# Kernel tail: final output transposes split between the Scalar and Vector engines, stores moved to the sync queue, last post-norm batched, PE kept busy

A Trainium2 kernel in raw Bass, reviewed for correctness before it was run.

## The reference

~~~python
import jax, jax.numpy as jnp
from jax import lax
import numpy as np
D_MODEL = 1024
BATCH = 1
SEQ = 256
DEPTH = 2
DEC_BATCH = 8
DEC_SEQ = 16
PAST_LEN = 512
CHUNK = 64
Q_BLOCK = 128
HEAD_DIM = 64
H_SB = 6
H_FOX = 6
H_DSA = 6
MIX_W = 6 * 64
IDX_HEADS = 4
IDX_DIM = 64
TOPK_MAX = 256
N_BRANCH = 3
D_FF = 2816
ROPE_THETA = 10000.0
EPS = 1e-6
FFN_RES = 0.5
N_MOD = 9
N_NORM = 6
SPLIT_SIZES = (3 * MIX_W, 3 * MIX_W, H_FOX, 3 * MIX_W, IDX_HEADS * IDX_DIM, IDX_DIM, IDX_HEADS, N_BRANCH * D_MODEL)
N_IN = 9 * MIX_W + H_FOX + IDX_HEADS * IDX_DIM + IDX_DIM + IDX_HEADS + N_BRANCH * D_MODEL
kernel_name = 'hybrid_streaming_sb_fox_dsa_step'
def rmsnorm(x, g):
    xf = x.astype(jnp.float32)
    y = xf * lax.rsqrt(jnp.mean(xf * xf, axis=-1, keepdims=True) + EPS)
    return (y * g.astype(jnp.float32)).astype(x.dtype)
def rotary(x, pos):
    half = x.shape[-1] // 2
    inv_freq = ROPE_THETA ** (-jnp.arange(half, dtype=jnp.float32) / half)
    ang = pos.astype(jnp.float32)[:, None] * inv_freq[None, :]
    cos = jnp.cos(ang)[None, :, None, :]
    sin = jnp.sin(ang)[None, :, None, :]
    xf = x.astype(jnp.float32)
    x1, x2 = xf[..., :half], xf[..., half:]
    return jnp.concatenate([x1 * cos - x2 * sin, x1 * sin + x2 * cos], axis=-1).astype(x.dtype)
def block_map(fn, q_args, q_pos):
    tq = q_pos.shape[0]
    qb = min(Q_BLOCK, tq)
    nb = tq // qb
    def split(a):
        return jnp.moveaxis(a.reshape(a.shape[0], nb, qb, *a.shape[2:]), 1, 0)
    xs = tuple(split(a) for a in q_args) + (q_pos.reshape(nb, qb),)
    out = lax.map(lambda args: fn(*args), xs)
    out = jnp.moveaxis(out, 0, 1)
    return out.reshape(out.shape[0], tq, *out.shape[3:])
def stick_breaking_attention(q, k, v, q_pos, k_pos):
    scale = HEAD_DIM ** -0.5
    def block(qb_, qp):
        z = jnp.einsum('bqhd,bkhd->bhqk', qb_, k).astype(jnp.float32) * scale
        mask = k_pos[None, :] < qp[:, None]
        log_keep = jnp.where(mask, jax.nn.log_sigmoid(-z), 0.0)
        suffix = lax.cumsum(log_keep, axis=3, reverse=True) - log_keep
        a = jnp.where(mask, jnp.exp(jax.nn.log_sigmoid(z) + suffix), 0.0)
        return jnp.einsum('bhqk,bkhd->bqhd', a.astype(v.dtype), v)
    return block_map(block, (q,), q_pos)
def forgetting_attention(q, k, v, g_q, g_k, q_pos, k_pos):
    scale = HEAD_DIM ** -0.5
    g_kt = jnp.swapaxes(g_k, 1, 2)
    def block(qb_, gq, qp):
        s = jnp.einsum('bqhd,bkhd->bhqk', qb_, k).astype(jnp.float32) * scale
        s = s + g_kt[:, :, None, :] - jnp.swapaxes(gq, 1, 2)[:, :, :, None]
        mask = k_pos[None, :] <= qp[:, None]
        p = jax.nn.softmax(jnp.where(mask, s, -jnp.inf), axis=-1)
        return jnp.einsum('bhqk,bkhd->bqhd', p.astype(v.dtype), v)
    return block_map(block, (q, g_q), q_pos)
def dsa_attention(q, k, v, q_idx, w_idx, k_idx, q_pos, k_pos):
    scale = HEAD_DIM ** -0.5
    topk = min(TOPK_MAX, k.shape[1] // 4)
    def block(qb_, qib, wib, qp):
        isc = jnp.einsum('bqhd,bkd->bqhk', qib, k_idx).astype(jnp.float32) * (IDX_DIM ** -0.5)
        isc = jnp.einsum('bqhk,bqh->bqk', jax.nn.relu(isc), wib.astype(jnp.float32)) * (IDX_HEADS ** -0.5)
        allowed = (k_pos[None, :] // CHUNK) <= (qp[:, None] // CHUNK)
        isc = jnp.where(allowed[None], isc, -jnp.inf)
        vals, idx = lax.top_k(isc, topk)
        valid = vals > -jnp.inf
        k_sel = jax.vmap(lambda kb, ib: kb[ib])(k, idx)
        v_sel = jax.vmap(lambda vb, ib: vb[ib])(v, idx)
        s = jnp.einsum('bqhd,bqkhd->bhqk', qb_, k_sel).astype(jnp.float32) * scale
        p = jax.nn.softmax(jnp.where(valid[:, None], s, -jnp.inf), axis=-1)
        return jnp.einsum('bhqk,bqkhd->bqhd', p.astype(v.dtype), v_sel)
    return block_map(block, (q, q_idx, w_idx), q_pos)
def swiglu(h, w_up, w_down):
    g, u = jnp.split(h @ w_up, 2, axis=-1)
    return (jax.nn.silu(g) * u) @ w_down
def token_mixing(h, pos, past, w_in, b_forget, w_branch, w_out):
    b, t, _ = h.shape
    offs = np.cumsum(SPLIT_SIZES)[:-1].tolist()
    qkv_sb, qkv_fox, f_logit, qkv_dsa, q_idx, k_idx, w_idx, gate_logit = jnp.split(h @ w_in, offs, axis=-1)
    q_sb, k_sb, v_sb = (a.reshape(b, t, H_SB, HEAD_DIM) for a in jnp.split(qkv_sb, 3, axis=-1))
    q_fox, k_fox, v_fox = (a.reshape(b, t, H_FOX, HEAD_DIM) for a in jnp.split(qkv_fox, 3, axis=-1))
    q_dsa, k_dsa, v_dsa = (a.reshape(b, t, H_DSA, HEAD_DIM) for a in jnp.split(qkv_dsa, 3, axis=-1))
    log_f = jax.nn.log_sigmoid(f_logit + b_forget)
    q_dsa = rotary(q_dsa, pos)
    k_dsa = rotary(k_dsa, pos)
    q_idx = rotary(q_idx.reshape(b, t, IDX_HEADS, IDX_DIM), pos)
    k_idx = rotary(k_idx[:, :, None, :], pos)[:, :, 0, :]
    new = (k_sb, v_sb, k_fox, v_fox, log_f, k_dsa, v_dsa, k_idx)
    if past is None:
        full = new
        k_pos = pos
    else:
        full = tuple(jnp.concatenate([p_, n_], axis=1) for p_, n_ in zip(past, new))
        k_pos = jnp.concatenate([jnp.arange(past[0].shape[1], dtype=jnp.int32), pos])
    ks_sb, vs_sb, ks_fox, vs_fox, lf_all, ks_dsa, vs_dsa, ks_idx = full
    lf = lf_all.astype(jnp.float32)
    g_all = lax.cumsum(lf, axis=1, reverse=True) - lf
    o_sb = stick_breaking_attention(q_sb, ks_sb, vs_sb, pos, k_pos)
    o_fox = forgetting_attention(q_fox, ks_fox, vs_fox, g_all[:, -t:], g_all, pos, k_pos)
    o_dsa = dsa_attention(q_dsa, ks_dsa, vs_dsa, q_idx, w_idx, ks_idx, pos, k_pos)
    y = jnp.stack([o.reshape(b, t, MIX_W) for o in (o_sb, o_fox, o_dsa)], axis=2)
    y = jnp.einsum('btnc,ncd->btnd', y, w_branch)
    gates = jax.nn.sigmoid(gate_logit.reshape(b, t, N_BRANCH, D_MODEL))
    merged = jnp.sum(gates * y, axis=2)
    return merged @ w_out, new
def trunk(x, c, pos, caches, norm_g, w_ada, b_ada, ffn_w_in, ffn_w_out, w_in, b_forget, w_branch, w_out):
    layer_states = []
    for l in range(DEPTH):
        mod = (jax.nn.silu(c) @ w_ada[l] + b_ada[l]).reshape(c.shape[0], N_MOD, D_MODEL)[:, :, None, :]
        h = rmsnorm(x, norm_g[l, 0]) * (1.0 + mod[:, 1]) + mod[:, 0]
        x = x + FFN_RES * mod[:, 2] * rmsnorm(swiglu(h, ffn_w_in[l, 0], ffn_w_out[l, 0]), norm_g[l, 1])
        h = rmsnorm(x, norm_g[l, 2]) * (1.0 + mod[:, 4]) + mod[:, 3]
        past = None if caches is None else tuple(a[l] for a in caches)
        h, st = token_mixing(h, pos, past, w_in[l], b_forget[l], w_branch[l], w_out[l])
        x = x + mod[:, 5] * rmsnorm(h, norm_g[l, 3])
        h = rmsnorm(x, norm_g[l, 4]) * (1.0 + mod[:, 7]) + mod[:, 6]
        x = x + FFN_RES * mod[:, 8] * rmsnorm(swiglu(h, ffn_w_in[l, 1], ffn_w_out[l, 1]), norm_g[l, 5])
        layer_states.append(st)
    states = tuple(jnp.stack(s, axis=0) for s in zip(*layer_states))
    return x, states
def setup_inputs(seed: int = 0) -> dict:
    key = jax.random.key(seed)
    ks = jax.random.split(key, 21)
    def nrm(k, shape):
        return jax.random.normal(k, shape, dtype=jnp.float32)
    kv_sb = (DEPTH, DEC_BATCH, PAST_LEN, H_SB, HEAD_DIM)
    kv_fox = (DEPTH, DEC_BATCH, PAST_LEN, H_FOX, HEAD_DIM)
    kv_dsa = (DEPTH, DEC_BATCH, PAST_LEN, H_DSA, HEAD_DIM)
    return {
        'x_prompt': nrm(ks[0], (BATCH, SEQ, D_MODEL)),
        'x_sample': nrm(ks[1], (DEC_BATCH, DEC_SEQ, D_MODEL)),
        'cache_sb_k': nrm(ks[2], kv_sb),
        'cache_sb_v': nrm(ks[3], kv_sb),
        'cache_fox_k': nrm(ks[4], kv_fox),
        'cache_fox_v': nrm(ks[5], kv_fox),
        'cache_fox_logf': jax.nn.log_sigmoid(1.0 + 0.5 * nrm(ks[6], (DEPTH, DEC_BATCH, PAST_LEN, H_FOX))),
        'cache_dsa_k': nrm(ks[7], kv_dsa),
        'cache_dsa_v': nrm(ks[8], kv_dsa),
        'cache_dsa_kidx': nrm(ks[9], (DEPTH, DEC_BATCH, PAST_LEN, IDX_DIM)),
        'c_prompt': nrm(ks[10], (BATCH, D_MODEL)),
        'c_sample': nrm(ks[11], (DEC_BATCH, D_MODEL)),
        'norm_g': 1.0 + 0.05 * nrm(ks[12], (DEPTH, N_NORM, D_MODEL)),
        'w_ada': nrm(ks[13], (DEPTH, D_MODEL, N_MOD * D_MODEL)) * (0.5 * D_MODEL ** -0.5),
        'b_ada': 0.02 * nrm(ks[14], (DEPTH, N_MOD * D_MODEL)),
        'ffn_w_in': nrm(ks[15], (DEPTH, 2, D_MODEL, 2 * D_FF)) * D_MODEL ** -0.5,
        'ffn_w_out': nrm(ks[16], (DEPTH, 2, D_FF, D_MODEL)) * D_FF ** -0.5,
        'w_in': nrm(ks[17], (DEPTH, D_MODEL, N_IN)) * D_MODEL ** -0.5,
        'b_forget': 1.0 + 0.1 * nrm(ks[18], (DEPTH, H_FOX)),
        'w_branch': nrm(ks[19], (DEPTH, N_BRANCH, MIX_W, D_MODEL)) * MIX_W ** -0.5,
        'w_out': nrm(ks[20], (DEPTH, D_MODEL, D_MODEL)) * D_MODEL ** -0.5,
    }
def reference(x_prompt, x_sample, cache_sb_k, cache_sb_v, cache_fox_k, cache_fox_v, cache_fox_logf,
              cache_dsa_k, cache_dsa_v, cache_dsa_kidx, c_prompt, c_sample,
              norm_g, w_ada, b_ada, ffn_w_in, ffn_w_out, w_in, b_forget, w_branch, w_out):
    pos_p = jnp.arange(x_prompt.shape[1], dtype=jnp.int32)
    pos_s = cache_sb_k.shape[2] + jnp.arange(x_sample.shape[1], dtype=jnp.int32)
    y_prompt, st_p = trunk(x_prompt, c_prompt, pos_p, None,
                           norm_g, w_ada, b_ada, ffn_w_in, ffn_w_out, w_in, b_forget, w_branch, w_out)
    caches = (cache_sb_k, cache_sb_v, cache_fox_k, cache_fox_v, cache_fox_logf,
              cache_dsa_k, cache_dsa_v, cache_dsa_kidx)
    y_sample, st_s = trunk(x_sample, c_sample, pos_s, caches,
                           norm_g, w_ada, b_ada, ffn_w_in, ffn_w_out, w_in, b_forget, w_branch, w_out)
    sb_k_p, sb_v_p, fox_k_p, fox_v_p, fox_logf_p, dsa_k_p, dsa_v_p, dsa_kidx_p = st_p
    sb_k_s, sb_v_s, fox_k_s, fox_v_s, fox_logf_s, dsa_k_s, dsa_v_s, dsa_kidx_s = st_s
    return (y_prompt, y_sample,
            sb_k_p, sb_v_p, fox_k_p, fox_v_p, fox_logf_p, dsa_k_p, dsa_v_p, dsa_kidx_p,
            sb_k_s, sb_v_s, fox_k_s, fox_v_s, fox_logf_s, dsa_k_s, dsa_v_s, dsa_kidx_s)
_drawn_inputs = setup_inputs
def setup_inputs(seed=0):
    import zlib
    import numpy as np
    out = dict(_drawn_inputs(seed))
    spreads = {}
    factors = {}
    for name, (base, spread) in spreads.items():
        noise = np.random.default_rng([zlib.crc32(name.encode()), seed]).standard_normal(out[name].shape)
        drawn = base * np.exp(spread * noise) if base else spread * noise
        out[name] = __import__('jax').numpy.asarray(drawn.astype(out[name].dtype))
    for name, factor in factors.items():
        out[name] = (out[name] * factor).astype(out[name].dtype)
    return out
~~~

## The kernel before

This version passed the check below.

Parts that the change does not touch are left out, as marked.

~~~python
import concourse.bass as bass
from concourse import mybir
from contextlib import ExitStack, contextmanager
ALU = mybir.AluOpType
ACT = mybir.ActivationFunctionType
AXX = mybir.AxisListType.X
F32 = mybir.dt.float32
BF16 = mybir.dt.bfloat16
P = 128
D = 1024
KD = D // P
NPROMPT = 256
NB = 8
NT = 16
NSAMPLE = NB * NT
T = NPROMPT + NSAMPLE
TT = T // P
DEPTH = 2
PAST = 512
KEYS = PAST + NT
PC = PAST // P
NH = 6
HD = 64
NPAIR = NH // 2
MIX = NH * HD
NBR = 3
SB, FOX, DSA = range(NBR)
IH = 4
FF = 2816
NFF = FF // P
NC = 9
NMOD = 9
EPS = 1e-6
SCALE = HD ** -0.5
TOPK_P = NPROMPT // 4
TOPK_S = KEYS // 4
NEG = -1e30
OUT = -2.0 ** 100
TAKEN = -3e38
COL_QKV = [0, 3 * MIX, 6 * MIX + NH]
COL_F = 6 * MIX
COL_IDX = 9 * MIX + NH
NIDX = IH * HD + HD + IH
COL_GATE = COL_IDX + NIDX
GATE_FIRST = [0, 1, 2]
GATE_INDEX = [3, 4, 5]
GATE_SCORE = [6, 7]
GATE_PROMPT = [[8, 9, 10], [11, 12], [13], [14], [15], [16]]
GATE_FIRST_UNIT = 17
PT_BANK = (5, 6, 4)
GATE_UNIT = {u: (18 + i // 2, i % 2) for i, u in enumerate((0, 1, 3, 4, 6, 7, 9, 10, 12, 13, 15, 16))}
ROUND_P = {0: 2, 2: 3, 3: 3}
ROUND_S = {0: 1, 1: 2, 3: 2, 4: 2, 6: 2, 7: 3, 9: 3, 10: 2}
GATE_HALVES = len(GATE_UNIT) // 2
PROBS_ACT = True
N_IN, N_OUT, N_PROJ, N_GATE, N_BRANCH, N_WOUT = 11, 8, 10, 8, 4, 2
N_ADA, N_ADA_FIRST = 18, 4
PAIRS = NFF
PLAIN, AHEAD = 2, 2
PLAIN_BANK = (4, 1)
SEVENS = PAIRS - PLAIN
KF = NFF // 2
SLAB = [(0, 6), (6, 5)]
SEVEN_OUT = 3
ADA_PAIR = {(0, 0): (4, 7, 10, 13, 16, 19), (0, 1): (5, 9, 13, 17), (1, 0): (4, 7, 10, 13, 16, 19), (1, 1): ()}
ADA_BASE = {(0, 0): N_ADA_FIRST, (0, 1): N_ADA, (1, 0): N_ADA + N_ADA_FIRST, (1, 1): 2 * N_ADA}
ADA_TILE, ADA_UNIT = (4, 8), range(6)
N_ADA_PROJ = len(ADA_TILE) + len(ADA_UNIT)
COEF_NORM, COEF_GAIN = (4, 5, 6, 7, 8, 9), (5, 6, 6, 8, 9, 9)
R_IN = [0, 0]
R_OUT = [R_IN[0] + N_IN - 1, 0]
R_PROJ = R_OUT[0] + N_OUT
R_GATE = R_PROJ + N_PROJ
R_BRANCH = R_GATE + N_GATE - 1
R_WOUT = R_BRANCH + N_BRANCH
R_IN[1] = R_WOUT + N_WOUT
R_OUT[1] = R_IN[1] + N_IN - 1
RINGS = R_OUT[1] + N_OUT
PROJ = [6, 7, 9, 8, 0, 1, 2, 3, 4, 5]
PLAIN_PROJ = 3
SEVEN_PROJ = N_PROJ - PLAIN_PROJ
PROJ_ORDER = [(0, 0), (1, 0), (0, 1), (0, 2), (1, 1), (1, 2), (2, 0), (2, 1), (2, 2)]
PTILES = len(PROJ_ORDER)
OUT_ORDER = [(0, 0), (0, 1), (1, 0), (2, 0), (1, 1), (2, 1)]
HALF = T // 2
GROUP = [slice(0, HALF), slice(HALF, T)]
PROMPT_PART = [slice(0, HALF), slice(HALF, NPROMPT)]
UNIT = 4
NU = NB * NPAIR // UNIT
NSTEP = NU * NBR
NCACHE = NB * NBR
KBUF, VBUF = 3, 4
# ... lines 93 to 114 left out
def program(nc, t):
    with ExitStack() as ctx:
        def sb(name, width):
            return ctx.enter_context(nc.sbuf_tensor(name, [P, width], F32))
        def sem(name):
            return ctx.enter_context(nc.semaphore(name))
        X = sb("X", KD * T)[:, :].rearrange("p (k t) -> p k t", k=KD)
        HR = sb("H", KD * T)
        H = HR[:, :].rearrange("p (k t) -> p k t", k=KD)
        BIG = sb("BIG", 24 * T)
        QR = sb("QR", 12960)
        RING = sb("RING", 2 * 4096)
        QKTR = sb("QKT", NBR * 2 * NPAIR * NPROMPT)
        QKT = QKTR[:, :].rearrange("p (r i a t) -> p r i a t", r=NBR, i=2, a=NPAIR)
        QBLKR = sb("QBLK", NBR * NPAIR * NB * 32)
        QBLK = QBLKR[:, :].rearrange(
            "p (r a b c) -> p r a b c", r=NBR, a=NPAIR, b=NB)
        OTR = sb("OT", NBR * NPAIR * T)
        OT = OTR[:, :].rearrange("p (g t) -> p g t", t=T)
        MOD = [sb(f"MOD{l}", NMOD * KD * NC)[:, :].rearrange("p (m c) -> p m c", c=NC) for l in range(DEPTH)]
        BG = [sb(f"BG{l}", 120) for l in range(DEPTH)]
        MASKR = sb("MASKS", 3 * 2 * NPROMPT)
        MASKS = MASKR[:, :].rearrange("p (r q k) -> p r q k", r=3, q=2)
        IDENT = sb("IDENT", P)
        ONES = sb("ONES", P)
        EPSC = sb("EPSC", 1)
        ROPE = sb("ROPE", TT * 2 * 32)[:, :].rearrange("p (t s d) -> p t s d", t=TT, s=2)
        ZERO = sb("ZERO", KEYS)
        OWN = sb("OWN", P + UNIT * NT)
        OWN_HEAD, OWN_ROW = OWN[:, 0:P], OWN[:, P:P + UNIT * NT]
        MSB = sb("MSB", NT)
        ROWS = sb("ROWS", 2 * NT)
        MFOX = sb("MFOX", NT)
        NORM = sb("NORM", 2 * T)
        RSTD, VAR = NORM[:, 0:T], NORM[:, T:2 * T]
        CT = sb("CT", KD * 32)[:, :].rearrange("p (k c) -> p k c", c=32)
        AR = sb("AR", P)
        DMBR = sb("DMB", KEYS)
        DMB = DMBR[:, 0:2 * NPROMPT].rearrange("p (q k) -> p q k", q=2)
        ST = sb("ST", 64)
        LF = sb("LF", 3 * TT * NH)[:, :].rearrange("p (s t h) -> p s t h", s=3, t=TT)
        BF = sb("BF", DEPTH * NH)
        FREG = sb("FREG", TT * 8)[:, :].rearrange("p (t h) -> p t h", t=TT)
# ... lines 158 to 161 left out
        HID = big(0, NFF * T).rearrange("p (j t) -> p j t", t=T)
        G = big(0, 24 * T).rearrange("p (j t) -> p j t", t=T)
        Y = qr(0, KD * T).rearrange("p (k t) -> p k t", t=T)
        SQ = OTR[:, 0:KD * T].rearrange("p (k t) -> p k t", t=T)
        MG = qr(6144, KD * T).rearrange("p (k t) -> p k t", t=T)
        MGT = qr(9216, T)
        FE = [qr(7680, T), qr(12288, T)]
        FT = qr(6144 + 2 * T, 2 * T).rearrange("p (j t) -> p j t", t=T)
        GU = qr(0, 4 * T).rearrange("p (s c) -> p s c", s=2)
# ... lines 171 to 173 left out
        SW = qr(3072, 6 * 512).rearrange("p (s v k c) -> p s v k c", s=2, v=3, k=KD // 2)
        SO = [[qr(3072 + 1536 * i, 768), qr(3840 + 1536 * i, 768), qr(6144 + 768 * i, 768)] for i in range(2)]
        TO = [QKTR[:, 0:KF * HALF], QBLKR[:, 0:KF * HALF], QKTR[:, KF * HALF:2 * KF * HALF], HR[:, 0:KF * HALF]]
        TO = [x.rearrange("p (k t) -> p k t", t=HALF) for x in TO]
        P1O, U2O, U43O = HR[:, 2112:2304], HR[:, 2304:2496], HR[:, 2496:2880]
        TH = OTR[:, 0:4 * 768].rearrange("p (v k t) -> p v k t", v=4, k=KD // 2)
        ADA = qr(8192, KD * 512).rearrange("p (k w) -> p k w", w=512)
        ADAP = big(5120, KD * 512).rearrange("p (k w) -> p k w", w=512)
        ADA_FIRST = [RING[:, 0:4096], RING[:, 4096:8192], qr(8192, 4096), big(4096, 4096)]
        ADA_FIRST = [a.rearrange("p (k w) -> p k w", w=512) for a in ADA_FIRST]
        BGR = [big(8192 + i * P, P) for i in range(DEPTH)]
        XIN = QKTR[:, 0:KD * 512].rearrange("p (k w) -> p k w", w=512)
        XGATE = QKTR[:, 0:KD * MIX].rearrange("p (k w) -> p k w", w=MIX)
        YOUT = qr(6144, 3072)
        QK = qr(0, NBR * TT * 2 * MIX).rearrange("p (r t c) -> p r t c", r=NBR, t=TT)
        VT = qr(6912, NBR * TT * MIX).rearrange("p (r t c) -> p r t c", r=NBR, t=TT)
        QX = 10368
        GS, GX, LFC = qr(QX, KEYS), qr(QX + KEYS, KEYS), qr(QX + 2 * KEYS, PC * 48)
        RT = QKTR[:, 3072:4608]
        P1P, U2P, U43P = qr(QX + 1248, HALF), qr(QX + 1248 + HALF, HALF), qr(QX + 1248 + T, T)
        TP = [x.rearrange("p (v k c) -> p v k c", v=4, k=KD // 2) for x in (big(1152, 3072), QKTR[:, 0:3072])]
        SH = [RING[:, 4096 * (v // 2) + 3072 + 512 * (v % 2):4096 * (v // 2) + 3584 + 512 * (v % 2)] for v in range(3)]
        SH = [x.rearrange("p (k c) -> p k c", c=P) for x in SH + [RING[:, 7680:8192]]]
        QI2 = qr(QX + 2080, IH * P).rearrange("p (h c) -> p h c", h=IH)
        RL, ISC = qr(QX, 1024), qr(QX + 1024, NPROMPT)
        WK = [RSTD[:, 0:P], VAR[:, 0:NPROMPT]]
        KNT = [RING[:, 3072:4096], RING[:, 7168:8192]]
        KNT = [KNT[r // 2][:, (r % 2) * MIX:(r % 2 + 1) * MIX].rearrange("p (g t) -> p g t", t=NT) for r in range(NBR)]
        WKS = RING[:, 7168 + MIX:7168 + MIX + KEYS]
        M8 = ST[:, 56:64]
        IDX = OTR[:, 0:TT * NIDX].rearrange("p (t c) -> p t c", t=TT)
        o = TT * NIDX
        KI2 = OTR[:, o:o + TT * P].rearrange("p (t c) -> p t c", t=TT); o += TT * P
        KIC = OTR[:, o:o + PC * NB * HD].rearrange("p (c w) -> p c w", c=PC); o += PC * NB * HD
        assert o <= NBR * NPAIR * T
        o = 0
        KIT = qr(o, 4 * KEYS).rearrange("p (b k) -> p b k", b=4); o += 4 * KEYS
        QIP = qr(o, IH * P).rearrange("p (h i c) -> p h i c", h=IH, i=4); o += IH * P
        QIT = qr(o, 2 * NPROMPT).rearrange("p (a t) -> p a t", a=2); o += 2 * NPROMPT
        KITP = qr(o, NPROMPT); o += NPROMPT
        assert o <= 6912
        EP, LP = (qr(i * 1536, 1536).rearrange("p (h k) -> p h k", h=NH) for i in (1, 2))
        ZP = [[qr(o, 768).rearrange("p (h k) -> p h k", h=NPAIR) for o in zs] for zs in ((0, 768), (6144, QX + 1536))]
        PTP = qr(3 * 1536, 1536).rearrange("p (h k q) -> p h k q", h=NH, k=2)
        GB = qr(QX, 1536).rearrange("p (h k) -> p h k", h=NH)
        KC = QKTR[:, 0:KBUF * PC * MIX].rearrange("p (s c w) -> p s c w", s=KBUF, c=PC)
        KT = [qr(i * 4608, UNIT * KEYS).rearrange("p (i k) -> p i k", i=UNIT) for i in range(2)]
        VC = [qr(o, PC * MIX).rearrange("p (c w) -> p c w", c=PC) for o in (3072, 10368, 6720, 8256)]
        VN = [qr(2112, MIX), qr(2496, MIX), qr(9792, MIX), MASKR[:, 2 * KEYS:2 * KEYS + MIX]]
        ES = [qr(11904 + i * KEYS, KEYS) for i in range(2)]
        ZS = DMBR[:, :]
        BX = [MASKR[:, i * KEYS:(i + 1) * KEYS] for i in range(2)]
        LS = BX[1]
        HALVES = BX[0].bitcast(BF16)
        PICK = HALVES[:, 0:NB * 2 * NT].rearrange("p (b c) -> p b c", b=NB)
        OUTS = HALVES[:, NB * 2 * NT:NB * 2 * NT + KEYS]
        OU = [NORM[:, (PC + 1) * P:(PC + 2) * P], AR[:, :]]
        PTS = NORM[:, 0:(PC + 1) * P].rearrange("p (c q) -> p c q", q=P)
# ... lines 232 to 237 left out
        PS = ctx.enter_context(nc.psum_tensor("PS", [P, 8, 512], F32))
        g_s = nc.dram_tensor("scr_g_sample", (NB * NH * NT, KEYS), F32, kind="Internal").ap()
        g_p = nc.dram_tensor("scr_g_prompt", (NH, NPROMPT), F32, kind="Internal").ap()
# ... lines 241 to 252 left out
        mod_ready, mod_free, coef_ready = sem("mod_ready"), sem("mod_free"), sem("coef_ready")
        sq_ready, sq_added, ms_ready, rstd_ready = sems("sq_ready"), sems("sq_added"), sems("ms_ready"), sems("rstd_ready")
        ys_ready = sem("ys_ready")
        h_ready, hs_ready, x_ready = sems("h_ready"), sems("hs_ready"), sems("x_ready")
        th_ready, sw_ready, gate_sums = sem("th_ready"), sem("sw_ready"), sem("gate_sums")
        p1_ready = sem("p1_ready")
# ... lines 259 to 294 left out
        br_free, mg_ready = sem("br_free"), sem("mg_ready")
        out_ready, out_stored = sem("out_ready"), sem("out_stored")
        block = ctx.enter_context(nc.Block())
        def settle(eng):
# ... lines 299 to 305 left out
            n = [0]
            def begin():
                settle(eng)
                eng.sem_clear(chain)
                n[0] = 0
            def link(ins):
                n[0] += 1
                ins.then_inc(chain, 1)
                eng.wait_ge(chain, n[0])
            return begin, link
        def sample_cols(ap):
            return ap[:, :, NPROMPT:T].rearrange("p k (b t) -> p k b t", b=NB)
        @block.sync
        def _(sp):
            sp.dma_start(qr(0, 2048).rearrange("p (t d) -> p t d", t=2),
                         t["x_prompt"].rearrange("o (t p) d -> p (o t) d", p=P)).then_inc(in_x, 16)
            sp.dma_start(qr(2048, 1024), t["x_sample"].rearrange("b t d -> (b t) d")).then_inc(in_x, 16)
            sp.dma_start(BIG[0:1, 0:D], t["c_prompt"]).then_inc(in_c, 16)
            sp.dma_start(BIG[1:NC, 0:D], t["c_sample"]).then_inc(in_c, 16)
            sp.dma_start(IDENT[:, :], t["k_ident"]).then_inc(in_id, 16)
            for l in range(DEPTH):
                sp.dma_start(BGR[l][0:72, :], t["b_ada"][l].rearrange("(m p) -> m p", p=P)).then_inc(bg_full, 16)
                sp.dma_start(BGR[l][72:120, :], t["norm_g"][l].rearrange("n (k p) -> (n k) p", p=P)).then_inc(bg_full, 16)
            def ada_weights(dst, a, full):
                w = t["w_ada"][a // N_ADA].rearrange("(k p) n -> p k n", p=P)
# ... lines 331 to 415 left out
            for a in range(N_ADA_FIRST):
# ... lines 417 to 419 left out
                for q in ((0,), (1,), (), (2, 3))[a]:
                    for dst, src in ffn_in(0, 0, XIN, 0):
                        sp.dma_start(dst[:, 2 * q:2 * q + 2, :], src[:, 2 * q:2 * q + 2, :]).then_inc(quarter_full[q], 16)
            sp.dma_start(MASKS, t["k_masks"]).then_inc(in_k, 16)
            sp.dma_start(ROPE, t["k_rope"]).then_inc(in_k, 16)
            sp.dma_start(OWN[:, :], t["k_own"]).then_inc(in_k, 16)
            sp.dma_start(MSB[:, :], t["k_msb"]).then_inc(in_k, 16)
            sp.dma_start(MFOX[:, :], t["k_mfox"]).then_inc(in_k, 16)
            for l in range(DEPTH):
                sp.dma_start(BF[:, l * NH:(l + 1) * NH], t["b_forget"][l:l + 1, :].to_broadcast([P, NH])).then_inc(in_k, 16)
            for l in range(DEPTH):
                first_two_in(l, 0)
                swiglu_weights(l, 0)
                w = t["w_in"][l].rearrange("(k p) n -> p k n", p=P)
                for i in range(N_PROJ):
# ... lines 435 to 461 left out
                    if i == 7:
                        sp.wait_ge(nf_stored, l * 16 + 16)
                        for b in range(NB):
                            sp.dma_start(GS[b * NH:(b + 1) * NH, PAST:KEYS],
                                         t["o_fox_logf_s"][l, b].rearrange("t h -> h t"),
                                         allow_slow_non_contiguous=True).then_inc(gn_full, 16)
                    if i == 9:
                        sp.wait_ge(g_ready, l * 2 + 2)
                        sp.dma_start(g_p, RSTD[0:NH, 0:NPROMPT]).then_inc(g_stored, 16)
                        sp.dma_start(g_s.rearrange("(g t) k -> g t k", t=NT),
                                     GX[0:48, :][:, None, :].to_broadcast([48, NT, KEYS])).then_inc(gs_stored, 16)
                def gates(g):
                    r = R_GATE + g - 1
# ... lines 475 to 483 left out
                sp.wait_ge(is_done, l + 1)
                sp.dma_start(GB, g_p.rearrange("(o h) k -> o h k", o=1).to_broadcast([P, NH, NPROMPT])).then_inc(gb_full, 16)
                gates(4)
                gates(5)
# ... lines 488 to 515 left out
                        sp.wait_ge(br_ready[DSA], l * KD + 2 * (i - 1))
                    load(l, r, by_k(l, r, w, i * 256, 256, k=9))
                w = t["w_out"][l].rearrange("(k p) n -> p k n", p=P)
                for i in range(N_WOUT):
                    r = R_WOUT + i
                    sp.wait_ge(br_ready[DSA], l * KD + 6 + 2 * i)
                    load(l, r, by_k(l, r, w, i * 512, 512))
                load_first_in(l, 1)
                if l + 1 < DEPTH:
                    sp.dma_start(MASKS, t["k_masks"]).then_inc(in_k, 16)
                first_two_in(l, 1)
                swiglu_weights(l, 1)
        @block.tensor
        def _(pe):
            def full(l, r):
                n = l * RINGS + r
                pe.wait_ge(slot_full[n % 2], 32 * (n // 2 + 1))
            pe.wait_ge(in_x, 32)
            pe.wait_ge(in_id, 16)
            for g in range(6):
                pe.wait_ge(xt_free, g + 1)
                for j in range(4):
                    k, tt = 4 * (g % 2) + j, g // 2
                    mm = pe.transpose(PS[:, g % 2, j * P:(j + 1) * P],
                                      qr(tt * 1024 + k * P, P), IDENT[:, :])
                mm.then_inc(xt_ready, 1)
            pe.wait_ge(c_ready, 1)
            for k in range(KD):
# ... lines 544 to 546 left out
            def mean(q, g):
                pe.wait_ge(sq_added[g], 7 * q + 7)
                pe.matmul(PS[:, 6 + g, 0:HALF], ONES[:, :], SQ[:, 0, GROUP[g]], start=True, stop=True).then_inc(ms_ready[g], 1)
            def ada_unit(w, bank=6, col=0):
                for k in range(KD):
# ... lines 552 to 587 left out
            def swiglu_in(l, f):
# ... lines 589 to 593 left out
                def pair_weights(p):
                    if p < 2:
                        return XIN, p
                    return ring(l, R_IN[f] + p // 2 - 1, KD, 512), p % 2
                lo, hi = slice(0, 4), slice(4, KD)
                def product(bank, g, a, x):
                    for k in range(4):
# ... lines 601 to 762 left out
            for l in range(DEPTH):
# ... lines 764 to 1057 left out
                def output(s):
                    pe.wait_ge(ou_ready, l * NSTEP + s + 2)
                    settle(pe)
                    pe.matmul(PS[:, 7, P:P + UNIT * NT], OU[s % 2], OWN_ROW, start=True, stop=True).then_inc(o_ready, 1)
                def turn_probs(s):
                    if s < NU:
# ... lines 1064 to 1153 left out
            def turned_out(n):
                tt, g = OUT_ORDER[n]
                pe.wait_ge(xt_free, 6 + n + 1)
                for j in range(4):
                    k = 4 * g + j
                    mm = pe.transpose(PS[:, n % 2, j * P:(j + 1) * P], X[:, k, tt * P:(tt + 1) * P], IDENT[:, :])
                mm.then_inc(xt_ready, 1)
            pe.wait_ge(y_free[0], 8 * 5 + 10)
            pe.wait_ge(x_ready[0], 56)
            turned_out(0)
            turned_out(1)
            mean(11, 1)
            pe.wait_ge(x_ready[1], 52)
            turned_out(2)
            turned_out(3)
            pe.wait_ge(x_ready[1], 56)
            turned_out(4)
            turned_out(5)
        @block.scalar
        def _(act):
            begin, link = chained(act, ach)
            A = nc.scalar.activation
            act.wait_ge(in_c, 32)
            A(BIG[0:NC, D:2 * D], BIG[0:NC, 0:D], ACT.Sigmoid).then_inc(c_act, 1)
            for g in range(6):
                act.wait_ge(xt_ready, g + 1)
                ins = A(X[:, 4 * (g % 2):4 * (g % 2) + 4, (g // 2) * P:(g // 2 + 1) * P],
                        PS[:, g % 2, :].rearrange("p (k t) -> p k t", k=4), ACT.Copy)
                ins.then_inc(xt_free, 1)
            act.wait_ge(xt_free, 2 + 6)
            act.sem_inc(x_turned, 1)
            def squares_of_x(e, g, ks):
                for k in ks:
                    act.wait_ge(x_ready[g], 8 * e + k + 1)
                    A(SQ[:, k, GROUP[g]], X[:, k, GROUP[g]], ACT.Square).then_inc(sq_ready[g], 1)
            def rstd(q, g):
                begin()
                act.wait_ge(ms_ready[g], q + 1)
                link(A(VAR[:, GROUP[g]], PS[:, 6 + g, 0:HALF], ACT.Ln, scale=1.0 / D, bias=EPSC[:, :]))
                A(RSTD[:, GROUP[g]], VAR[:, GROUP[g]], ACT.Exp, scale=-0.5).then_inc(rstd_ready[g], 1)
            def modulate_prompt(e, g, ks):
                l, i = divmod(e, 3)
# ... lines 1196 to 1271 left out
            for l in range(DEPTH):
# ... lines 1273 to 1298 left out
                def store(name, r, src):
                    cols = slice(0, MIX) if src is VT else slice(MIX, 2 * MIX)
                    act.dma_start(t[f"o_{name}_p"][l].rearrange("o (t p) h d -> p (o t) (h d)", p=P),
                                  src[:, r, 0:2, cols]).then_inc(stored, 16)
                    act.dma_start(t[f"o_{name}_s"][l].rearrange("b t h d -> (b t) (h d)"), src[:, r, 2, cols]).then_inc(stored, 16)
                rstd(2 * b + 1, 1)
                squares_of_x(b + 1, 1, range(KD))
# ... lines 1306 to 1522 left out
                for m in range(KD):
                    take_y(b, m, 0)
                rstd(2 * b + 1, 0)
                take_y(b, 0, 1)
                take_y(b, 1, 1)
# ... lines 1528 to 1530 left out
                take_y(b, 3, 1)
                rstd(2 * b + 2, 0)
                take_y(b, 4, 1)
                modulate_prompt(b + 1, 0, range(4))
                take_y(b, 5, 1)
                modulate_prompt(b + 1, 0, range(4, KD))
                take_y(b, 6, 1)
                take_y(b, 7, 1)
                take_rest(b)
                swiglu_in(l, 1)
                take_ffn(l, 1)
                if l + 1 < DEPTH:
                    take_rest(b + 1)
            def taken_out(n):
                tt, g = OUT_ORDER[n]
                act.wait_ge(xt_ready, 6 + n + 1)
                out = YOUT[:, tt * D + g * 512:tt * D + g * 512 + 512]
                A(out, PS[:, n % 2, :], ACT.Copy).then_inc(xt_free, 1)
                act.wait_ge(xt_free, 8 + n + 1)
                cols = slice(g * 512, g * 512 + 512)
                if tt < 2:
                    act.dma_start(t["o_y_p"][0, tt * P:(tt + 1) * P, cols], out).then_inc(out_stored, 16)
                else:
                    act.dma_start(t["o_y_s"].rearrange("b t d -> (b t) d")[:, cols], out).then_inc(out_stored, 16)
            taken_out(0)
            taken_out(1)
            rstd(11, 1)
            for n in range(2, 6):
                taken_out(n)
            act.wait_ge(out_stored, 96)
        @block.gpsimd
        def _(pool):
            for l in range(DEPTH):
                def load_values(n):
                    r, b = divmod(n, NB)
                    cv = t[("cache_sb_v", "cache_fox_v", "cache_dsa_v")[r]]
                    pool.dma_start(VC[n % VBUF], cv[l, b].rearrange("(c p) h d -> p c (h d)", p=P)).then_inc(v_full[n % VBUF], 16)
                def load_new_values(n):
                    r, b = divmod(n, NB)
                    nv = t[("o_sb_v_s", "o_fox_v_s", "o_dsa_v_s")[r]]
                    pool.dma_start(VN[n % VBUF][0:NT, :], nv[l, b].rearrange("t h d -> t (h d)")).then_inc(v_full[n % VBUF], 16)
                def load_bias(s):
# ... lines 1573 to 1599 left out
        def _(dve):
            begin, link = chained(dve, vch)
            V = nc.vector
            for s, n in ((xt_free, 2), (gu_free, 3), (y_free[0], 2), (y_free[1], 2), (mod_free, 1), (bg_free, 1), (p_free, 3),
                         (it_free, 2), (relu_free, 1), (o_free, 1), (kt_free, 1), (pv_ready, 2), (ou_ready, 1), (br_free, 6),
                         (zs_ready, 2)):
                dve.sem_inc(s, n)
            begin()
            link(V.memset(ONES[:, :], 1.0))
            link(V.memset(EPSC[:, :], EPS))
            link(V.memset(ZERO[:, :], 0.0))
# ... lines 1611 to 1616 left out
            link(V.tensor_copy(CT[:, :, 0:NC], PS[:, 2, 0:KD * NC].rearrange("p (k c) -> p k c", c=NC)))
            link(V.tensor_copy(ROWS[:, :].rearrange("p (z t) -> p z t", z=2), IDENT[:, 0:NT][:, None, :].to_broadcast([P, 2, NT])))
            dve.sem_inc(c_silu, 1)
            dve.wait_ge(x_turned, 1)
            for g in range(2):
                dve.sem_inc(x_ready[g], KD)
            def add_squares(q, g, ks):
                for k in ks:
# ... lines 1625 to 1629 left out
            def per_sample(l, m):
                return MOD[l][:, m:m + KD, 1:NC][..., None].to_broadcast([P, KD, NB, NT])
            def scale_x(e):
                l, i = divmod(e, 3)
                link(V.tensor_tensor(sample_cols(H), sample_cols(X), per_sample(l, (3 * i + 1) * KD), ALU.mult))
            def pre_norm(e, g):
                l, i = divmod(e, 3)
                dve.wait_ge(rstd_ready[g], 2 * e + 1)
                if g == 0:
                    for k in range(KD):
                        V.tensor_tensor(H[:, k, 0:HALF], X[:, k, 0:HALF], RSTD[:, 0:HALF], ALU.mult).then_inc(hs_ready[0], 1)
                    return
                begin()
                for k in range(KD + 1):
                    if k < KD:
                        V.tensor_tensor(H[:, k, HALF:NPROMPT], X[:, k, HALF:NPROMPT], RSTD[:, HALF:NPROMPT], ALU.mult)
                        V.tensor_tensor(H[:, k, NPROMPT:T], H[:, k, NPROMPT:T], RSTD[:, NPROMPT:T], ALU.mult).then_inc(vch, 1)
                    if k:
                        dve.wait_ge(vch, k)
                        hs = H[:, k - 1, NPROMPT:T].rearrange("p (b t) -> p b t", b=NB)
                        V.tensor_tensor(hs, hs, per_sample(l, 3 * i * KD)[:, k - 1], ALU.add).then_inc(hs_ready[1], 1)
            def scale_y(b, m):
                l, i = divmod(b, 3)
                dve.wait_ge(y_free[1], 8 * b + m + 3)
                ys = Y[:, m, NPROMPT:T].rearrange("p (b t) -> p b t", b=NB)
                V.tensor_tensor(ys, ys, per_sample(l, (3 * i + 2) * KD)[:, m], ALU.mult).then_inc(ys_ready, 1)
            def post_norm(b, g):
                dve.wait_ge(rstd_ready[g], 2 * b + 2)
                if g == 0:
                    dve.wait_ge(y_free[0], 8 * b + 10)
                else:
                    dve.wait_ge(ys_ready, 8 * b + 8)
                begin()
                for k in range(KD + 2):
                    if k < KD:
                        y = Y[:, k, GROUP[g]]
                        V.tensor_tensor(y, y, RSTD[:, GROUP[g]], ALU.mult).then_inc(vch, 1)
                    if 1 <= k <= KD:
                        dve.wait_ge(vch, k)
                        x = X[:, k - 1, GROUP[g]]
                        V.tensor_tensor(x, x, Y[:, k - 1, GROUP[g]], ALU.add).then_inc(x_ready[g], 1)
                    if k >= 2 and b < 5:
                        add_squares(2 * b + 2, g, (k - 2,))
                dve.wait_ge(x_ready[g], 8 * b + 16)
            def ada_rows(a, bank=6):
                dve.wait_ge(acc_ready, a + 1)
                V.tensor_copy(AR[:, :], PS[:, bank, 0:P]).then_inc(ar_ready, 1)
            def ada_columns(a, bank=7):
                l, m = divmod(a, N_ADA)
                dve.wait_ge(mod_ready, a + 1)
                V.tensor_tensor(MOD[l][:, m * 4:m * 4 + 4, :], PS[:, bank, 0:P].rearrange("p (m c) -> p m c", c=32)[:, :, 0:NC],
                                BG[l][:, m * 4:m * 4 + 4][..., None].to_broadcast([P, 4, NC]), ALU.add).then_inc(mod_free, 1)
            def coefficients(l, parts, a):
                begin()
# ... lines 1684 to 1707 left out
            def swiglu_in(l, f):
# ... lines 1709 to 1725 left out
                for p in range(PAIRS):
# ... lines 1727 to 1733 left out
                    else:
# ... lines 1735 to 1744 left out
                        V.tensor_tensor(U43.rearrange("p (g t) -> p g t", g=2), bb[:, 0:T].rearrange("p (g t) -> p g t", g=2),
                                        U2[:, None, :].to_broadcast([P, 2, HALF]), ALU.add).then_inc(vch, 1)
                        dve.wait_ge(vch, 2)
                        V.tensor_tensor(out[:, 3 * HALF:4 * HALF], bb[:, GROUP[0]], U43[:, GROUP[1]], ALU.add).then_inc(vch, 1)
# ... lines 1749 to 1803 left out
            def swiglu_out(l, f):
# ... lines 1805 to 1810 left out
                for q in range(2 * SEVEN_OUT):
# ... lines 1812 to 1825 left out
                    V.tensor_tensor(U43O.rearrange("p (g t) -> p g t", g=2), PS[:, 5:7, 0:HALF],
                                    U2O[:, None, :].to_broadcast([P, 2, HALF]), ALU.add).then_inc(vch, 1)
                    dve.wait_ge(vch, 2)
                    V.tensor_tensor(out[:, 3 * HALF:4 * HALF], PS[:, 5, 0:HALF], U43O[:, GROUP[1]], ALU.add).then_inc(po_taken, 1)
                    dve.wait_ge(y_ready[1], 8 * b + 2 * mp + 2)
                    V.tensor_tensor(out[:, HALF:3 * HALF].rearrange("p (g t) -> p g t", g=2), PS[:, 1:3, 0:HALF],
                                    U43O.rearrange("p (g t) -> p g t", g=2), ALU.add).then_inc(po_taken, 1)
                    dve.wait_ge(po_taken, 3 * n + 3)
                    dve.sem_inc(ysum_ready, 1)
                    if mp:
                        for m in (2 * mp - 2, 2 * mp - 1):
                            scale_y(b, m)
                            for g in range(2):
                                add_squares(2 * b + 1, g, (m,))
                for m in (2 * SEVEN_OUT - 2, 2 * SEVEN_OUT - 1):
                    scale_y(b, m)
                    for g in range(2):
                        add_squares(2 * b + 1, g, (m,))
            def boundary(b):
                last = range(KD) if b % 3 == 1 else (6, 7)
                add_squares(2 * b + 1, 0, last)
                post_norm(b, 0)
                if b < 5:
                    pre_norm(b + 1, 0)
                for m in last:
                    add_squares(2 * b + 1, 1, (m,))
                    scale_y(b, m)
                post_norm(b, 1)
                if b < 5:
                    begin()
                    scale_x(b + 1)
                    pre_norm(b + 1, 1)
            def rotate(x, heads, tt):
                n = heads * HD
                x = x.rearrange("p (h s d) -> p h s d", s=2, d=32)
                a = RT[:, 0:n].rearrange("p (h s d) -> p h s d", s=2, d=32)
                b = RT[:, 768:768 + n].rearrange("p (h s d) -> p h s d", s=2, d=32)
                cos = ROPE[:, tt, 0, :][:, None, None, :].to_broadcast([P, heads, 2, 32])
                sin = ROPE[:, tt, 1, :][:, None, :].to_broadcast([P, heads, 32])
                link(V.tensor_tensor(a, x, cos, ALU.mult))
                link(V.tensor_tensor(b[:, :, 0, :], x[:, :, 1, :], sin, ALU.mult))
# ... lines 1867 to 1882 left out
            def first_norm(q):
                k = slice(2 * q, 2 * q + 2)
                begin()
                dve.wait_ge(mod_ready, q + 1)
                new = PS[:, 0, 0:P].rearrange("p (i m c) -> p i m c", i=2, c=32)[:, :, :, 0:NC]
                bias = BG[0][:, 0:2 * KD].rearrange("p (i m) -> p i m", i=2)[:, :, k]
                mod = MOD[0][:, 0:2 * KD, :].rearrange("p (i m) c -> p i m c", i=2)[:, :, k, :]
                ins = V.tensor_tensor(mod, new, bias[..., None].to_broadcast([P, 2, 2, NC]), ALU.add)
                ins.then_inc(mod_free, 1)
                dve.wait_ge(mod_free, q + 2)
                gain = BG[0][:, 72 + 2 * q:72 + 2 * q + 2][..., None].to_broadcast([P, 2, NC])
                scale = MOD[0][:, KD + 2 * q:KD + 2 * q + 2, :]
                link(V.scalar_tensor_tensor(out=scale, in0=scale, scalar=1.0, in1=gain, op0=ALU.add, op1=ALU.mult))
                dve.sem_inc(coef_ready, 1)
                for g in range(2):
                    dve.wait_ge(rstd_ready[g], 1)
                link(V.tensor_tensor(sample_cols(H)[:, k], sample_cols(X)[:, k], per_sample(0, KD)[:, k], ALU.mult))
                for i in (2 * q, 2 * q + 1):
                    V.tensor_tensor(H[:, i, 0:HALF], X[:, i, 0:HALF], RSTD[:, 0:HALF], ALU.mult).then_inc(hs_ready[0], 1)
                V.tensor_tensor(H[:, k, HALF:NPROMPT], X[:, k, HALF:NPROMPT],
                                RSTD[:, HALF:NPROMPT][:, None, :].to_broadcast([P, 2, NPROMPT - HALF]), ALU.mult)
                link(V.tensor_tensor(H[:, k, NPROMPT:T], H[:, k, NPROMPT:T],
                                     RSTD[:, NPROMPT:T][:, None, :].to_broadcast([P, 2, NSAMPLE]), ALU.mult))
                hs = sample_cols(H)[:, k]
                V.tensor_tensor(hs, hs, per_sample(0, 0)[:, k], ALU.add).then_inc(hs_ready[1], 2)
# ... lines 1908 to 1913 left out
            for l in range(DEPTH):
# ... lines 1915 to 1942 left out
                def assembled(u):
# ... lines 1944 to 1955 left out
                    V.tensor_tensor(U43P.rearrange("p (g t) -> p g t", g=2), PS[:, 1, 0:T].rearrange("p (g t) -> p g t", g=2),
                                    U2P[:, None, :].to_broadcast([P, 2, HALF]), ALU.add).then_inc(vch, 1)
                    dve.wait_ge(vch, 1)
                    V.tensor_tensor(qr(base + step + HALF, HALF), PS[:, 1, GROUP[0]], U43P[:, GROUP[1]], ALU.add).then_inc(pp_taken, 1)
# ... lines 1960 to 1971 left out
                bf = BF[:, l * NH:(l + 1) * NH]
                V.tensor_tensor(LF[:, 0, :, :], FREG[:, :, 0:NH], bf[:, None, :].to_broadcast([P, TT, NH]), ALU.add).then_inc(logf_arg, 1)
                link(V.memset(QBLK, 0.0))
                for u in range(SEVEN_PROJ):
# ... lines 1976 to 1992 left out
                    if u == 4:
# ... lines 1994 to 1997 left out
                        link(V.memset(RSTD[0:NH, NPROMPT - 1:NPROMPT], 0.0))
                        reverse_scan(RSTD[0:NH, 0:NPROMPT - 1], VAR[0:NH, 1:NPROMPT], ZERO[0:NH, 1:NPROMPT], 0).then_inc(g_ready, 1)
                coefficients(l, ((1, 1), (2, 0), (2, 1)), (l + 1) * N_ADA - 1)
                for r in range(NBR):
# ... lines 2002 to 2044 left out
                def biased(it):
                    r, qt = it // 2, it % 2
                    n = seen(qt)
                    Z = [z[:, :, 0:n] for z in ZP[qt]]
# ... lines 2049 to 2053 left out
                    for z in range(2):
                        S = PS[:, 2 * z:2 * z + 2, :].rearrange("p b (h k) -> p (b h) k", h=2)[:, 0:NPAIR, 0:n]
# ... lines 2056 to 2071 left out
                def probs(it):
                    Z = ZP[it % 2]
# ... lines 2074 to 2191 left out
_INS = ["x_prompt", "x_sample", "cache_sb_k", "cache_sb_v", "cache_fox_k", "cache_fox_v", "cache_fox_logf",
        "cache_dsa_k", "cache_dsa_v", "cache_dsa_kidx", "c_prompt", "c_sample", "norm_g", "w_ada", "b_ada",
        "ffn_w_in", "ffn_w_out", "w_in", "b_forget", "w_branch", "w_out"]
_P, _S = (DEPTH, 1, NPROMPT), (DEPTH, NB, NT)
_STATE = [("sb_k", (NH, HD)), ("sb_v", (NH, HD)), ("fox_k", (NH, HD)), ("fox_v", (NH, HD)), ("fox_logf", (NH,)),
          ("dsa_k", (NH, HD)), ("dsa_v", (NH, HD)), ("dsa_kidx", (HD,))]
_OUTS = ([("o_y_p", (1, NPROMPT, D)), ("o_y_s", (NB, NT, D))]
         + [(f"o_{n}_p", _P + s) for n, s in _STATE] + [(f"o_{n}_s", _S + s) for n, s in _STATE])
def shape_constants():
# ... lines 2201 to 2204 left out
    pos = np.concatenate([np.arange(NPROMPT), np.tile(PAST + np.arange(NT), NB)]).astype(np.float32)
# ... lines 2206 to 2208 left out
    tq = np.tile(np.arange(NT), 2 * UNIT)[:, None]
# ... lines 2210 to 2219 left out
def kernel(**inputs):
# ... lines 2221 to 2227 left out
    t = {n: nc.dram_tensor(n, a.shape, _mybir.dt.from_np(a.dtype), kind="ExternalInput").ap() for n, a in arrays.items()}
    t.update({n: nc.dram_tensor(n, s, F32, kind="ExternalOutput").ap() for n, s in _OUTS})
# ... lines 2230 to 2233 left out
~~~

## The change

The change shortens the end of the kernel, after the last feed-forward block. The Vector engine evacuates transposed output tiles 0, 1 and 5, and the Scalar engine runs the last `rstd` at once and then takes tiles 2, 3 and 4. The sync engine issues all six output stores as tiles become ready. The last post-norm for group 1 is done in two four-row batches instead of eight single rows, and eight spare matmuls keep the PE clock warm while it waits for that norm.

~~~diff
--- before.py
+++ after.py
@@ -314,8 +314,11 @@
                 eng.wait_ge(chain, n[0])
             return begin, link
         def sample_cols(ap):
             return ap[:, :, NPROMPT:T].rearrange("p k (b t) -> p k b t", b=NB)
+        def out_rows(n):
+            tt, g = OUT_ORDER[n]
+            return YOUT[:, tt * D + g * 512:tt * D + g * 512 + 512]
         @block.sync
         def _(sp):
             sp.dma_start(qr(0, 2048).rearrange("p (t d) -> p t d", t=2),
                          t["x_prompt"].rearrange("o (t p) d -> p (o t) d", p=P)).then_inc(in_x, 16)
@@ -524,8 +527,17 @@
                 if l + 1 < DEPTH:
                     sp.dma_start(MASKS, t["k_masks"]).then_inc(in_k, 16)
                 first_two_in(l, 1)
                 swiglu_weights(l, 1)
+            for n in range(6):
+                tt, g = OUT_ORDER[n]
+                cols = slice(g * 512, g * 512 + 512)
+                sp.wait_ge(xt_free, 8 + n + 1)
+                if tt < 2:
+                    sp.dma_start(t["o_y_p"][0, tt * P:(tt + 1) * P, cols], out_rows(n)).then_inc(out_stored, 16)
+                else:
+                    sp.dma_start(t["o_y_s"].rearrange("b t d -> (b t) d")[:, cols], out_rows(n)).then_inc(out_stored, 16)
+            sp.wait_ge(out_stored, 96)
         @block.tensor
         def _(pe):
             def full(l, r):
                 n = l * RINGS + r
@@ -1162,8 +1174,10 @@
             pe.wait_ge(x_ready[0], 56)
             turned_out(0)
             turned_out(1)
             mean(11, 1)
+            for _ in range(8):
+                pe.matmul(PS[:, 4, 0:HALF], ONES[:, :], MASKS[:, 0, 0, 0:HALF], start=True, stop=True)
             pe.wait_ge(x_ready[1], 52)
             turned_out(2)
             turned_out(3)
             pe.wait_ge(x_ready[1], 56)
@@ -1540,25 +1554,12 @@
                 swiglu_in(l, 1)
                 take_ffn(l, 1)
                 if l + 1 < DEPTH:
                     take_rest(b + 1)
-            def taken_out(n):
-                tt, g = OUT_ORDER[n]
+            rstd(11, 1)
+            for n in (2, 3, 4):
                 act.wait_ge(xt_ready, 6 + n + 1)
-                out = YOUT[:, tt * D + g * 512:tt * D + g * 512 + 512]
-                A(out, PS[:, n % 2, :], ACT.Copy).then_inc(xt_free, 1)
-                act.wait_ge(xt_free, 8 + n + 1)
-                cols = slice(g * 512, g * 512 + 512)
-                if tt < 2:
-                    act.dma_start(t["o_y_p"][0, tt * P:(tt + 1) * P, cols], out).then_inc(out_stored, 16)
-                else:
-                    act.dma_start(t["o_y_s"].rearrange("b t d -> (b t) d")[:, cols], out).then_inc(out_stored, 16)
-            taken_out(0)
-            taken_out(1)
-            rstd(11, 1)
-            for n in range(2, 6):
-                taken_out(n)
-            act.wait_ge(out_stored, 96)
+                A(out_rows(n), PS[:, n % 2, :], ACT.Copy).then_inc(xt_free, 1)
         @block.gpsimd
         def _(pool):
             for l in range(DEPTH):
                 def load_values(n):
@@ -1840,8 +1841,21 @@
                 for m in (2 * SEVEN_OUT - 2, 2 * SEVEN_OUT - 1):
                     scale_y(b, m)
                     for g in range(2):
                         add_squares(2 * b + 1, g, (m,))
+            def taken_out(n):
+                dve.wait_ge(xt_ready, 6 + n + 1)
+                V.tensor_copy(out_rows(n), PS[:, n % 2, :]).then_inc(xt_free, 1)
+            def last_norm():
+                dve.wait_ge(rstd_ready[1], 12)
+                dve.wait_ge(ys_ready, 48)
+                begin()
+                r = RSTD[:, HALF:T][:, None, :].to_broadcast([P, KD // 2, HALF])
+                for i in range(2):
+                    y, x = Y[:, 4 * i:4 * i + 4, HALF:T], X[:, 4 * i:4 * i + 4, HALF:T]
+                    link(V.tensor_tensor(y, y, r, ALU.mult))
+                    V.tensor_tensor(x, x, y, ALU.add).then_inc(x_ready[1], 4)
+                taken_out(5)
             def boundary(b):
                 last = range(KD) if b % 3 == 1 else (6, 7)
                 add_squares(2 * b + 1, 0, last)
                 post_norm(b, 0)
@@ -1849,8 +1863,13 @@
                     pre_norm(b + 1, 0)
                 for m in last:
                     add_squares(2 * b + 1, 1, (m,))
                     scale_y(b, m)
+                if b == 5:
+                    taken_out(0)
+                    taken_out(1)
+                    last_norm()
+                    return
                 post_norm(b, 1)
                 if b < 5:
                     begin()
                     scale_x(b + 1)
~~~

## The check

The check is the build for the chip, then a run in the instruction-level simulator with its race detector on. The run must end, and the outputs must be finite and agree with the reference within bounds. The ways it can end:

A. it passes
B. a data race: two accesses to the same memory (SBUF, PSUM or DRAM) that nothing orders, a PSUM bank conflict among them
C. a semaphore race: a wait that different increments can meet, or an increment or clear that is not ordered with a wait and can change what the wait sees
D. deadlock or hang: instructions wait on each other for ever, whether the build finds the cycle, the simulator stops, or the run times out
E. NaN or inf turns up in an output or on the way
F. wrong values: finite, but they differ from the reference by more than the check allows
G. a read of memory that was never written or still holds another tile's data, or an access out of bounds
H. the build refuses the kernel: no space, an operand or instruction that the hardware rules do not allow, or a check of the builder such as low-precision accumulation
I. the chip stops the program with an error

## The review, before the run

**Counts on `xt_free`.** DVE adds 2 at the start and ACT adds 6 for the input turns, so the tail starts at 8. `turned_out(n)` waits for 7+n, copy n adds one, and the store of tile n waits for 9+n (`sp.wait_ge(xt_free, 8 + n + 1)`). The totals balance at 14. The old code had one engine making all six increments, so value 9+n meant that copies 0 to n were done. Two engines now share the counter, so each handover needs its own ordering.

**Handover DVE to ACT (copies 1 and 2): safe.** `turned_out(2)` needs `x_ready[1]` at 52. That comes only from `last_norm`, which follows `taken_out(1)` on DVE, with `begin()` and a `link` between them. ACT waits for `xt_ready` 9, so copy 2 follows copy 1.

**Handover ACT to DVE (copies 4 and 5): not ordered.**
- `turned_out(4)` waits for `xt_free` 11. `turned_out(5)` waits for 12, which means copies 0 to 3 are done.
- ACT starts copy 4 at `xt_ready` 11. DVE starts `taken_out(5)` at `xt_ready` 12. Tile 5 is in bank 1 and tile 4 in bank 0, so PE never waits for copy 4.
- With the counter at 12, either copy 4 or copy 5 can make it 13. SP's store of tile 4 waits for exactly 13.
- If DVE were first, SP would store `out_rows(4)` while ACT still writes it.
- By likely timing copy 4 wins. ACT starts it straight after copy 3, while tile 5 still needs four transposes and a copy. The values are then probably right, but nothing in the program enforces that order. A race detector should object to the wait.

**`x_ready[1]`: safe.** It stands at 48 before the last boundary. The two increments of 4 give 52 and 56, which match PE's waits. The first batch covers rows 0 to 3, which tiles 2 and 3 use; the second covers rows 4 to 7 for tiles 4 and 5.

**`last_norm`: safe.** It waits for `rstd_ready[1]` 12 and `ys_ready` 48, the same values as `post_norm(5, 1)`. The multiply is linked before the add. Shapes are [P, 4, 192] throughout.

**Deadlock: none found.** DVE finishes the group 1 squares before `taken_out(0)`. PE can do tiles 0 and 1 on counter values 7 and 8, then the mean. ACT runs `rstd(11, 1)` without waiting for any tile.

**Banks 0, 1 and 7: safe.** Each rewrite of bank 0 or 1 waits for the previous copy from it. The mean stays in bank 7.

**Spare matmuls into bank 4.** No later instruction shown reads the result. They follow `mean(11, 1)`, which waits for `sq_added[1]` 84, so the DVE reads in the seven-product code are finished. A late ACT read of a group 1 plain product in bank 4 cannot be excluded from the visible lines. The old tail guarded banks 0 and 1 with `y_free[0]` and not `y_free[1]`, which makes them an unlikely home for that product but says nothing of bank 4.

**Operand `MASKS[:, 0, 0, 0:HALF]`.** It is not reloaded after layer 1, so it holds `BX[0]` leftovers, including bf16 `PICK` and `OUTS`. The DMA of `k_masks` initialised it. Finite bf16 pairs read as fp32 stay finite, and 128 times 2^100 is about 1.6e32. `TAKEN` is used on other buffers. The layer's consumers order the old writes before PE.

**`YOUT`: safe for reuse.** DVE writes tile 0 after `xt_ready` 7, by which time PE has finished with the weight sums that share QR.

**Stores: safe apart from tile 4.** The store indexing is unchanged. Six stores of 16 give 96, which SP waits for.

The place that deserves the least trust is the pair of unordered `xt_free` increments from copies 4 and 5, against SP's wait for 13.

Chances: A 17%, B 14%, C 62%, D 2%, E 1%, F 2%, G 1%, H 1%, I 0%.
Forecast: C.

## The result

The version failed with a semaphore race.

~~~text
SemaphoreRace: SP (I-747) waits for semaphore $109 xt_free >= 13, which can be met by Activation (I-14899) (incremented it to 13) and also by DVE (I-21472) (incremented it to 14): on hardware the wait may pass after either.
~~~

## The repair

A later version passed the same check. Against the failing version:

~~~diff
--- before.py
+++ after.py
@@ -525,19 +525,22 @@
                     load(l, r, by_k(l, r, w, i * 512, 512))
                 load_first_in(l, 1)
                 if l + 1 < DEPTH:
                     sp.dma_start(MASKS, t["k_masks"]).then_inc(in_k, 16)
                 first_two_in(l, 1)
                 swiglu_weights(l, 1)
             for n in range(6):
                 tt, g = OUT_ORDER[n]
                 cols = slice(g * 512, g * 512 + 512)
-                sp.wait_ge(xt_free, 8 + n + 1)
+                if n in (0, 1, 5):
+                    sp.wait_ge(out_ready, min(n, 2) + 1)
+                else:
+                    sp.wait_ge(xt_free, 8 + n - 1)
                 if tt < 2:
                     sp.dma_start(t["o_y_p"][0, tt * P:(tt + 1) * P, cols], out_rows(n)).then_inc(out_stored, 16)
                 else:
                     sp.dma_start(t["o_y_s"].rearrange("b t d -> (b t) d")[:, cols], out_rows(n)).then_inc(out_stored, 16)
             sp.wait_ge(out_stored, 96)
         @block.tensor
         def _(pe):
             def full(l, r):
                 n = l * RINGS + r
@@ -1159,19 +1162,22 @@
                         if m == 0 and k == 3:
                             mean(2 * b + 1, 0)
                         if m == 4 and k == 5:
                             mean(2 * b + 2, 0)
                     mm.then_inc(y_ready[1], 1)
                 swiglu_in(l, 1)
                 swiglu_out(l, 1)
             def turned_out(n):
                 tt, g = OUT_ORDER[n]
-                pe.wait_ge(xt_free, 6 + n + 1)
+                if n in (2, 3):
+                    pe.wait_ge(out_ready, n - 1)
+                elif n > 3:
+                    pe.wait_ge(xt_free, 6 + n - 1)
                 for j in range(4):
                     k = 4 * g + j
                     mm = pe.transpose(PS[:, n % 2, j * P:(j + 1) * P], X[:, k, tt * P:(tt + 1) * P], IDENT[:, :])
                 mm.then_inc(xt_ready, 1)
             pe.wait_ge(y_free[0], 8 * 5 + 10)
             pe.wait_ge(x_ready[0], 56)
             turned_out(0)
             turned_out(1)
             mean(11, 1)
@@ -1838,19 +1844,19 @@
                             scale_y(b, m)
                             for g in range(2):
                                 add_squares(2 * b + 1, g, (m,))
                 for m in (2 * SEVEN_OUT - 2, 2 * SEVEN_OUT - 1):
                     scale_y(b, m)
                     for g in range(2):
                         add_squares(2 * b + 1, g, (m,))
             def taken_out(n):
                 dve.wait_ge(xt_ready, 6 + n + 1)
-                V.tensor_copy(out_rows(n), PS[:, n % 2, :]).then_inc(xt_free, 1)
+                V.tensor_copy(out_rows(n), PS[:, n % 2, :]).then_inc(out_ready, 1)
             def last_norm():
                 dve.wait_ge(rstd_ready[1], 12)
                 dve.wait_ge(ys_ready, 48)
                 begin()
                 r = RSTD[:, HALF:T][:, None, :].to_broadcast([P, KD // 2, HALF])
                 for i in range(2):
                     y, x = Y[:, 4 * i:4 * i + 4, HALF:T], X[:, 4 * i:4 * i + 4, HALF:T]
                     link(V.tensor_tensor(y, y, r, ALU.mult))
                     V.tensor_tensor(x, x, y, ALU.add).then_inc(x_ready[1], 4)
~~~

## Which parts matter

Each of these was run through the same check:

- only the part of the repair at lines 534 to 534 (from `sp.wait_ge(xt_free, 8 + n + 1)`) of the failing version: deadlocked ("DeadlockException: Deadlock detected! / simulate(): machine quiescent with 5 timeline(s) still parked — deadlock: /   core 0 I-21479: parked on SemWait { wait: SyncWait { sync_type: semaphore, id: 97, ant_name: Some("barrier_Pool_Activation_PE_DVE_SP_release"), wait_mode: sem_ge_imm, wait_value: Some(1), wait_reg: None }, receive_overhead_ns: 4 }")
- only the part of the repair at lines 1168 to 1168 (from `pe.wait_ge(xt_free, 6 + n + 1)`) of the failing version: deadlocked ("DeadlockException: Deadlock detected! / simulate(): machine quiescent with 25 timeline(s) still parked — deadlock: /   core 0 I-11905: parked on DeviceAcquire { device: Engine { engine: PE, component: WAIT_STAGE }, role: OTHER, parts: DeviceParts { mask: 65535, mode: 0 } }")
- only the part of the repair at lines 1847 to 1847 (from `V.tensor_copy(out_rows(n), PS[:, n % 2, :]).then_inc(xt_free, 1)`) of the failing version: deadlocked ("DeadlockException: Deadlock detected! / simulate(): machine quiescent with 25 timeline(s) still parked — deadlock: /   core 0 I-11907: parked on DeviceAcquire { device: Engine { engine: PE, component: WAIT_STAGE }, role: OTHER, parts: DeviceParts { mask: 65535, mode: 0 } }")
- the repair without its part at lines 534 to 534 (from `sp.wait_ge(xt_free, 8 + n + 1)`) of the failing version: deadlocked ("DeadlockException: Deadlock detected! / simulate(): machine quiescent with 5 timeline(s) still parked — deadlock: /   core 0 I-21477: parked on SemWait { wait: SyncWait { sync_type: semaphore, id: 97, ant_name: Some("barrier_Pool_Activation_PE_DVE_SP_release"), wait_mode: sem_ge_imm, wait_value: Some(1), wait_reg: None }, receive_overhead_ns: 4 }")
- the repair without its part at lines 1168 to 1168 (from `pe.wait_ge(xt_free, 6 + n + 1)`) of the failing version: deadlocked ("DeadlockException: Deadlock detected! / simulate(): machine quiescent with 25 timeline(s) still parked — deadlock: /   core 0 I-11907: parked on DeviceAcquire { device: Engine { engine: PE, component: WAIT_STAGE }, role: OTHER, parts: DeviceParts { mask: 65535, mode: 0 } }")
- the repair without its part at lines 1847 to 1847 (from `V.tensor_copy(out_rows(n), PS[:, n % 2, :]).then_inc(xt_free, 1)`) of the failing version: deadlocked ("DeadlockException: Deadlock detected! / simulate(): machine quiescent with 25 timeline(s) still parked — deadlock: /   core 0 I-11905: parked on DeviceAcquire { device: Engine { engine: PE, component: WAIT_STAGE }, role: OTHER, parts: DeviceParts { mask: 65535, mode: 0 } }")

## Why

**The fault.** Two engines increment `xt_free` in the tail, and their last two increments are not ordered.

At the start of the tail the counter is 8: DVE's initial 2 plus six input copies on ACT. Every copy then adds one, and SP waits with `sp.wait_ge(xt_free, 8 + n + 1)`.

- Copies 0 and 1 (DVE) bring it to 9 and 10.
- Copies 2 and 3 (ACT) bring it to 11 and 12.
- Copies 4 (ACT, `for n in (2, 3, 4):`) and 5 (DVE, `taken_out(5)`) bring it to 13 and 14, in either order.

The earlier handover is ordered. PE issues `turned_out(2)` only after `x_ready[1]` reaches 52, which DVE's `last_norm()` produces after `taken_out(1)`. The last handover is not. Tile 4 is turned into bank 0 and tile 5 into bank 1, since the bank is `n % 2`. `turned_out(5)` waits for 6 + 5 + 1 = 12, which copies 0 to 3 satisfy. After that PE raises `xt_ready` to 12 and DVE may copy tile 5. Nothing makes DVE wait for copy 4.

SP's wait for tile 4 is 8 + 4 + 1 = 13. That is the wait in the message. In the simulated run ACT made it 13 and DVE 14, but DVE's increment could equally have been the thirteenth.

In the version before, all these increments came from ACT in program order, so 13 could only mean that copy 4 was done.

**The repair.** It gives each engine its own counter in the tail. `taken_out` now increments `out_ready`, which DVE takes to 1, 2 and 3 for tiles 0, 1 and 5. `xt_free` is left to ACT, which takes it to 9, 10 and 11 for tiles 2, 3 and 4. The waits follow:

- SP waits for `out_ready` 1, 2 and 3 (`min(n, 2) + 1`) and for `xt_free` 9, 10 and 11 (`8 + n - 1`).
- PE waits for `out_ready` 1 and 2 before it reuses banks 0 and 1 for tiles 2 and 3 (`n - 1`).
- PE waits for `xt_free` 9 and 10 before tiles 4 and 5 (`6 + n - 1`).

PE's old waits for tiles 0 and 1 asked for 7 and 8, which the input phase already supplied, so they are dropped.

This cures the race. The store of tile 4 now waits for a value that only ACT's third tail copy can produce.

**What the part runs show.** The three parts form one renumbering, and every non-empty proper subset of them deadlocked when run.

- The SP part alone waits for an `out_ready` that nothing increments.
- The PE part alone stalls at `turned_out(2)` for the same reason.
- With only the DVE part, or without the PE part, `turned_out(2)` waits for `xt_free` 9 while it stays at 8.
- Without the DVE part, `turned_out(2)` again waits for an `out_ready` that stays at 0.
- Without the SP part, `xt_free` ends at 11 and SP's wait for 12 never passes.

These deadlocks show that producer and waits must change together. They do not single out one curing line.

The spare matmuls, the batched `last_norm()`, `out_rows` and the move of the stores to SP stay in the passing version and are not the fault.

A smaller change that should order the two increments is a wait in DVE for `xt_free` 13 before copy 5, keeping one counter. It was not run.

Part of the program is left out, so that `out_ready` starts the tail at 0 is inferred from the passing run rather than read.

## On a chip

It could do harm: if DVE's copy 5 finished first, SP could store `out_rows(4)` while ACT was still writing it, and part of `o_y_p` could be stale. The Trainium skill's page "Trainium Architecture — The Big Picture" says the engines run in parallel and synchronize only through semaphores, so nothing forbids that order. The simulated run had ACT first, and no chip run is shown.

## The review in hindsight

The review was right about both the letter and the place. The deciding step was to split the shared counter by engine and test each handover. It saw that `x_ready[1]` orders copies 1 and 2. It then saw that tile 5 is in the other bank, so "PE never waits for copy 4".

With the counter at 12, it concluded that "either copy 4 or copy 5 can make it 13" and named SP's wait for exactly 13. The tool reported that wait and those two engines, with ACT at 13 and DVE at 14, which is also the timing the review expected.

Its account of the consequence, a store of `out_rows(4)` during ACT's write, is an order the code allows. The open doubt about the spare matmuls into bank 4 came to nothing: they remain unchanged in the version that passed.

## What to carry to other kernels

When work that increments one semaphore is split between two engines, totals that still balance do not prove that each wait means what it meant before. For each wait value, list every increment that could be the one to reach it, and find what orders those of different engines. Double-buffered banks often remove that order, because neighbouring items no longer wait for each other. If no order is found, add one, or give each engine its own counter and renumber the producer and every waiter together, checking that each waiter still covers every producer it depends on: here every partial renumbering that was run deadlocked.
